# A change to a kernel

A Trainium2 kernel in Tile for eight cores. Each change is traced through the code before it is run; then its result is given, and at the end why.

## The inputs

From the reference program:

~~~python
D_MODEL = 1024
BATCH = 1
SEQ = 4096
DEPTH = 1
D_MIX = D_MODEL
HEAD_DIM = 64
N_HEADS = 8
N_KV_HEADS = 2
Q_PER_KV = N_HEADS // N_KV_HEADS
D_ATTN = N_HEADS * HEAD_DIM
D_KV = N_KV_HEADS * HEAD_DIM
WINDOW = 128
BLOCK = 128
N_GM_GROUPS = 8
GM_GROUP_DIM = 64
D_GM = N_GM_GROUPS * GM_GROUP_DIM
CHUNK = 128
D_IN = D_ATTN + 2 * D_KV + D_ATTN + 3 * D_GM
EPS = 1e-6
NEG_INF = -1e30
kernel_name = "hymba_style_bidir_attn_gmlp_hybrid"
_first_inputs = setup_float32
_narrow_inputs = setup_float32
_drawn_inputs = setup_float32
def setup_float32(seed: int = 0) -> dict:
    key = jax.random.key(0)
    ks = jax.random.split(key, 12)
    f32 = jnp.float32
    x = jax.random.normal(ks[0], (BATCH, SEQ, D_MODEL), f32)
    c = jax.random.normal(ks[1], (BATCH, D_MODEL), f32)
    w_ada = jax.random.normal(ks[2], (DEPTH, D_MODEL, 3 * D_MODEL), f32) * D_MODEL ** -0.5
    b_ada = jax.random.normal(ks[3], (DEPTH, 3 * D_MODEL), f32) * 0.02
    norm_gain = 1.0 + 0.01 * jax.random.normal(ks[4], (DEPTH, D_MODEL), f32)
    w_in = jax.random.normal(ks[5], (DEPTH, D_MODEL, D_IN), f32) * D_MODEL ** -0.5
    q_gain = 1.0 + 0.01 * jax.random.normal(ks[6], (DEPTH, HEAD_DIM), f32)
    k_gain = 1.0 + 0.01 * jax.random.normal(ks[7], (DEPTH, HEAD_DIM), f32)
    sink = jax.random.normal(ks[8], (DEPTH, N_HEADS), f32) * 0.5
    w_s = jax.random.normal(ks[9], (DEPTH, N_GM_GROUPS, CHUNK, CHUNK), f32) * (0.5 * CHUNK ** -0.5)
    b_s = 1.0 + 0.01 * jax.random.normal(ks[10], (DEPTH, N_GM_GROUPS, CHUNK), f32)
    w_out = jax.random.normal(ks[11], (DEPTH, D_MIX, D_MODEL), f32) * D_MIX ** -0.5
    return {"x": x, "c": c, "w_ada": w_ada, "b_ada": b_ada, "norm_gain": norm_gain,
            "w_in": w_in, "q_gain": q_gain, "k_gain": k_gain, "sink": sink,
            "w_s": w_s, "b_s": b_s, "w_out": w_out}
def setup_float32(seed=0):
    import zlib
    import numpy as np
    out = dict(_first_inputs(seed))
    spreads = {}
    factors = {'norm_gain': 8.0, 'q_gain': 8.0, 'k_gain': 8.0, 'sink': 8.0, 'b_s': 8.0}
    for name, (base, spread) in spreads.items():
        noise = np.random.default_rng([zlib.crc32(name.encode()), seed]).standard_normal(out[name].shape)
        drawn = base * np.exp(spread * noise) if base else spread * noise
        out[name] = __import__('jax').numpy.asarray(drawn.astype(out[name].dtype))
    for name, factor in factors.items():
        out[name] = (out[name] * factor).astype(out[name].dtype)
    return out
def setup_float32(seed=0):
    out = dict(_narrow_inputs(seed))
    wider = {'norm_gain': 3.51, 'q_gain': 6.61, 'k_gain': 7.17, 'b_s': 6.65}
    for name, times in wider.items():
        mean = out[name].mean()
        out[name] = (mean + times * (out[name] - mean)).astype(out[name].dtype)
    return out
def setup_float32(seed=0):
    import zlib
    import numpy as np
    out = dict(_drawn_inputs(seed))
    spreads = {}
    factors = {}
    for name, (base, spread) in spreads.items():
        noise = np.random.default_rng([zlib.crc32(name.encode()), seed]).standard_normal(out[name].shape)
        drawn = base * np.exp(spread * noise) if base else spread * noise
        out[name] = __import__('jax').numpy.asarray(drawn.astype(out[name].dtype))
    for name, factor in factors.items():
        out[name] = (out[name] * factor).astype(out[name].dtype)
    return out
def setup_inputs():
    return {k: jnp.asarray(v).astype(jnp.bfloat16) for k, v in setup_float32(0).items()}
~~~

## The kernel

This version passes the check below.

~~~python
import numpy as np
import ml_dtypes
from concourse import bass, mybir
from concourse import replica_groups as rg
BF = mybir.dt.bfloat16
F32 = mybir.dt.float32
AF = mybir.ActivationFunctionType
OP = mybir.AluOpType
AX = mybir.AxisListType
BNP = ml_dtypes.bfloat16
EPS = 1e-6
NEG = -1e30
CORES = ("core_a", "core_b", "hbm")
def input_shard_spec():
    return {"w_ada": (None, None, CORES), "b_ada": (None, CORES)}
def kernel(tc, ins, outs):
    nc = tc.nc
    x, c, w_ada, b_ada = ins["x"], ins["c"], ins["w_ada"], ins["b_ada"]
    norm_gain, w_in = ins["norm_gain"], ins["w_in"]
    q_gain, k_gain, sink = ins["q_gain"], ins["k_gain"], ins["sink"]
    w_s, b_s, w_out = ins["w_s"], ins["b_s"], ins["w_out"]
    out = outs[0]
    qi = np.arange(128)[:, None]
    ki = np.arange(384)[None, :]
    dist = np.abs(ki - 128 - qi).astype(np.float32)
    dist = np.where(dist <= 128, dist, np.float32(1e32)).astype(np.float32)
    dist_c = nc.inline_tensor(dist.astype(BNP))
    ident_c = nc.inline_tensor(np.eye(128).astype(BNP))
    edge = np.zeros((8, 256), np.float32)
    edge[0, :128] = -NEG
    edge[7, 128:] = -NEG
    edge_c = nc.inline_tensor(edge.astype(BNP))
    gsel = np.zeros((8, 3, 128), np.float32)
    for i in range(3):
        gsel[5 + i, i, :] = 1.0
    gsel_c = nc.inline_tensor(gsel.reshape(8, 384))
    pid = nc.sync.partition_id()
    prv = (pid + 7) % 8
    nxt = (pid + 1) % 8
    with (
        tc.sbuf_pool(name="cst", bufs=1) as cst,
        tc.sbuf_pool(name="w2", bufs=2) as w2,
        tc.sbuf_pool(name="w3", bufs=3) as w3,
        tc.psum_pool(name="acc", bufs=3) as pacc,
        tc.psum_pool(name="psc", bufs=2) as psc,
        tc.psum_pool(name="ptr", bufs=2) as ptr,
        tc.psum_pool(name="po", bufs=1) as po,
    ):
        every = cst.tile([8, 384], F32, name="every")
        recv = cst.tile([128, 7, 4, 1024], BF, name="recv")
        with tc.collective(
            replica_groups=[list(range(8))], shared_outs=[every[:], recv[:]], sems=6
        ) as cc:
            negh = cst.tile([128, 8], F32, name="negh")
            nc.vector.memset(negh[:], -0.5)
            warm = w2.tile([128, 512], BF, tag="b1", name="warm")
            nc.vector.memset(warm[:], 0.0)
            wact = cst.tile([128, 8], F32, name="wact")
            nc.scalar.activation(out=wact[:], in_=negh[:], func=AF.Tanh)
            def rsqrt_(dst, src, add):
                n = dst.shape[-1]
                nc.gpsimd.tensor_scalar(out=dst, in0=src, scalar1=add, scalar2=None, op0=OP.add)
                nc.gpsimd.tensor_tensor(out=dst, in0=dst, in1=negh[:, 0:n], op=OP.pow)
            crow = cst.tile([8, 128], BF, name="crow")
            nc.sync.dma_start(out=crow[:], in_=c[0, :].rearrange("(k p) -> k p", p=128))
            ident = cst.tile([128, 128], BF, name="ident")
            nc.scalar.dma_start(out=ident[:], in_=ident_c[:, :])
            wada = [w2.tile([128, 4, 384], BF, tag="pT", name=f"wada{i}") for i in range(2)]
            for i in range(2):
                nc.sync.dma_start(
                    out=wada[i][:],
                    in_=w_ada[0, i * 512 : i * 512 + 512, :].rearrange("(k p) n -> p k n", p=128),
                )
            brow = cst.tile([1, 384], BF, name="brow")
            nc.scalar.dma_start(out=brow[:], in_=b_ada[:, :])
            xt = [None] * 6
            for b in (1, 2, 3, 4, 0, 5):
                xt[b] = cst.tile([128, 1024], BF, name=f"x{b}")
                if b == 0:
                    src = x[0, bass.ds(prv * 512 + 384, 128), :]
                elif b == 5:
                    src = x[0, bass.ds(nxt * 512, 128), :]
                else:
                    src = x[0, bass.ds(pid * 512 + (b - 1) * 128, 128), :]
                nc.sync.dma_start(out=xt[b][:], in_=src)
            stg = cst.tile([10, 128], BF, name="stg")
            nc.scalar.dma_start(out=stg[0:8, :], in_=norm_gain[0, :].rearrange("(k p) -> k p", p=128))
            for i, gsrc in enumerate((q_gain, k_gain)):
                for hh in range(2):
                    nc.scalar.dma_start(out=stg[8 + i : 9 + i, hh * 64 : hh * 64 + 64], in_=gsrc[:, :])
            distf = cst.tile([128, 384], BF, name="distf")
            nc.scalar.dma_start(out=distf[:], in_=dist_c[:, :])
            erow = cst.tile([128, 256], BF, name="erow")
            nc.gpsimd.memset(erow[:], 0.0)
            nc.sync.dma_start(out=erow[0:1, :], in_=edge_c[bass.ds(pid, 1), :])
            sinkb = cst.tile([128, 8], BF, name="sinkb")
            nc.scalar.dma_start(out=sinkb[:], in_=sink[0:1, :].to_broadcast([128, 8]))
            def wload(name, c0, n):
                t = cst.tile([128, 8, n], BF, name=name)
                return t, w_in[0, :, c0 : c0 + n].rearrange("(k p) n -> p k n", p=128)
            wkv, src = wload("wkv", 512, 256)
            nc.sync.dma_start(out=wkv[:], in_=src)
            identf = cst.tile([8, 8], F32, name="identf")
            nc.vector.tensor_copy(out=identf[:], in_=ident[0:8, 0:8])
            wps = po.tile([128, 512], F32, tag="o", name="wps")
            for i in range(10):
                nc.tensor.matmul(wps[:], warm[:, 0:128], warm[:], start=True, stop=True, skip_group_check=True)
            cps = ptr.tile([128, 8], BF, tag="tr", name="cps")
            nc.tensor.transpose(cps[:], crow[:], ident[0:8, 0:8])
            th = cst.tile([128, 8], F32, name="cth")
            nc.scalar.activation(out=th[:], in_=cps[:], func=AF.Tanh, scale=0.5)
            cond = cst.tile([128, 8], BF, name="cond")
            nc.vector.scalar_tensor_tensor(
                out=cond[:], in0=th[:], scalar=1.0, in1=cps[:], op0=OP.add, op1=OP.mult
            )
            aps = ptr.tile([128, 384], F32, tag="tr", name="aps")
            for k in range(8):
                nc.tensor.matmul(
                    aps[0:1, :], cond[:, k : k + 1], wada[k // 4][:, k % 4, :], start=(k == 0), stop=(k == 7)
                )
            mine = cst.tile([1, 384], F32, name="mine")
            nc.vector.scalar_tensor_tensor(
                out=mine[:], in0=aps[0:1, :], scalar=0.5, in1=brow[:], op0=OP.mult, op1=OP.add
            )
            inc = cc.remote_dma_broadcast_einops(
                every[:], mine[:], remote_sem=cc.sems[5], repeat="R p f -> S (R p) f"
            )
            cc.wait_inc(cc.sems[5], inc, acquire=[every[:]])
            def gated(name, c0, n):
                t, src = wload(name, c0, n)
                nc.gpsimd.tensor_copy(out=t[0:1, 0, 0:1], in_=mine[0:1, 0:1])
                nc.sync.dma_start(out=t[:], in_=src)
                return t
            wq = gated("wq", 0, 512)
            wvg = gated("wvg", 1792, 512)
            wga = gated("wga", 768, 512)
            wgg = gated("wgg", 2304, 512)
            wu = gated("wu", 1280, 512)
            ws = cst.tile([128, 8, 128], BF, name="ws")
            nc.gpsimd.tensor_copy(out=ws[0:1, 0, 0:1], in_=mine[0:1, 0:1])
            nc.sync.dma_start(out=ws[:], in_=w_s[0].rearrange("g t s -> t g s"))
            bsb = cst.tile([8, 128], BF, name="bsb")
            nc.sync.dma_start(out=bsb[:], in_=b_s[0])
            gself = cst.tile([8, 384], F32, name="gself")
            nc.sync.dma_start(out=gself[:], in_=gsel_c[:, :])
            wo = cst.tile([128, 8, 1024], BF, name="wo")
            nc.gpsimd.tensor_copy(out=wo[0:1, 0, 0:1], in_=mine[0:1, 0:1])
            nc.sync.dma_start(out=wo[:], in_=w_out[0].rearrange("(k p) n -> p k n", p=128))
            ssx = cst.tile([128, 6], F32, name="ssx")
            rsx = cst.tile([128, 6], F32, name="rsx")
            hT = cst.tile([128, 8, 512], BF, name="hT")
            junk = hT[:].rearrange("p (a b) c -> p a (b c)", b=2)
            own = [pacc.tile([128, 2, 4, 128], BF, tag="acc", name=f"hown{i}") for i in range(3)]
            own.append(po.tile([128, 2, 4, 128], BF, tag="o", name="hown3"))
            hal = [psc.tile([128, 4, 2, 128], BF, tag="sc", name=f"hhal{i}") for i in range(2)]
            for b in (1, 2, 3, 4, 0, 5):
                if b % 2:
                    nc.scalar.activation(
                        out=junk[:, 0, :], in_=xt[b][:], func=AF.Square, accum_out=ssx[:, b : b + 1]
                    )
                else:
                    nc.vector.tensor_tensor_reduce(
                        out=junk[:, 1, :], in0=xt[b][:], in1=xt[b][:], scale=1.0, scalar=0.0,
                        op0=OP.mult, op1=OP.add, accum_out=ssx[:, b : b + 1],
                    )
                rsqrt_(rsx[:, b : b + 1], ssx[:, b : b + 1], 1024 * EPS)
                xh = w2.tile([128, 1024], BF, tag="b2", name=f"xh{b}")
                nc.vector.tensor_scalar(
                    out=xh[:], in0=xt[b][:], scalar1=rsx[:, b : b + 1], scalar2=None, op0=OP.mult
                )
                for k in range(8):
                    if 1 <= b <= 4:
                        dst = own[k // 2][:, k % 2, b - 1, :]
                    else:
                        dst = hal[k // 4][:, k % 4, b // 5, :]
                    nc.tensor.transpose(dst, xh[:, k * 128 : k * 128 + 128], ident[:])
            gps = ptr.tile([128, 10], BF, tag="tr", name="gps")
            nc.tensor.transpose(gps[:], stg[:], ident[0:10, 0:10])
            gcol = cst.tile([128, 10], F32, name="gcol")
            nc.vector.tensor_copy(out=gcol[:], in_=gps[:])
            kg = cst.tile([128, 1], F32, name="kg")
            nc.vector.scalar_tensor_tensor(
                out=kg[:], in0=gcol[:, 8:9], scalar=-8.0, in1=gcol[:, 9:10], op0=OP.mult, op1=OP.mult
            )
            ng32 = cst.tile([128, 8], F32, name="ng32")
            nc.vector.tensor_scalar(out=ng32[:], in0=gcol[:, 0:8], scalar1=32.0, scalar2=None, op0=OP.mult)
            cols = ptr.tile([128, 3, 8], F32, tag="tr", name="cols")
            for t in range(3):
                nc.tensor.transpose(cols[:, t, :], every[:, t * 128 : t * 128 + 128], identf[:])
            ada = cst.tile([128, 24], F32, name="ada")
            nc.vector.tensor_copy(out=ada[:].rearrange("p (r t) -> p t r", t=3), in_=cols[:])
            g32 = cst.tile([128, 8], F32, name="g32")
            nc.vector.scalar_tensor_tensor(
                out=g32[:], in0=ada[:, 8:16], scalar=1.0, in1=ng32[:], op0=OP.add, op1=OP.mult
            )
            hH = cst.tile([128, 8, 256], BF, tag="s4", name="hH")
            for k in range(8):
                sg_, sh_ = g32[:, k : k + 1], ada[:, k : k + 1]
                so = own[k // 2][:, k % 2, :, :].rearrange("p b t -> p (b t)")
                if k % 2 == 0:
                    nc.vector.tensor_scalar(out=hT[:, k, :], in0=so, scalar1=sg_, scalar2=sh_, op0=OP.mult, op1=OP.add)
                else:
                    nc.scalar.activation(out=hT[:, k, :], in_=so, func=AF.Identity, scale=sg_, bias=sh_)
            for k in range(8):
                sg_, sh_ = g32[:, k : k + 1], ada[:, k : k + 1]
                sh = hal[k // 4][:, k % 4, :, :].rearrange("p b t -> p (b t)")
                if k % 2 == 0:
                    nc.scalar.activation(out=hH[:, k, :], in_=sh, func=AF.Identity, scale=sg_, bias=sh_)
                else:
                    nc.vector.tensor_scalar(out=hH[:, k, :], in0=sh, scalar1=sg_, scalar2=sh_, op0=OP.mult, op1=OP.add)
            def hblk(b, k):
                if b == 0:
                    return hH[:, k, 0:128]
                if b == 5:
                    return hH[:, k, 128:256]
                return hT[:, k, (b - 1) * 128 : b * 128]
            nbias = cst.tile([128, 8, 384], BF, name="nbias")
            for h in range(8):
                nc.vector.tensor_scalar(
                    out=nbias[:, h, :], in0=distf[:], scalar1=2.0 ** -(h + 1), scalar2=None, op0=OP.mult
                )
            e0 = cst.tile([128, 128], BF, name="e0")
            nc.gpsimd.memset(e0[:], 0.0)
            nc.gpsimd.memset(e0[0:1, :], 1.0)
            nsink = cst.tile([128, 8], F32, name="nsink")
            nc.vector.tensor_scalar(out=nsink[:], in0=sinkb[:], scalar1=-1.0, scalar2=None, op0=OP.mult)
            kTz = cst.tile([128, 2, 768], BF, name="kTz")
            nc.gpsimd.memset(kTz[64:128, 0, :], 0.0)
            nc.gpsimd.memset(kTz[0:64, 1, :], 0.0)
            vt = cst.tile([128, 6, 128], BF, name="vt")
            ssk = cst.tile([128, 3, 4], F32, name="ssk")
            rk = cst.tile([128, 3, 4], F32, name="rk")
            for pr, (ba, bb) in enumerate(((1, 2), (3, 4), (0, 5))):
                ps = pacc.tile([128, 2, 256], F32, tag="acc", name=f"kv{pr}")
                for i, b in enumerate((ba, bb)):
                    for k in range(8):
                        nc.tensor.matmul(ps[:, i, :], hblk(b, k), wkv[:, k, :], start=(k == 0), stop=(k == 7))
                sq = w2.tile([128, 2, 128], F32, tag="b2", name=f"ksq{pr}")
                nc.scalar.activation(out=sq[:], in_=ps[:, :, 0:128], func=AF.Square)
                nc.vector.tensor_reduce(
                    out=ssk[:, pr, :], in_=sq[:].rearrange("p i (g d) -> p (i g) d", d=64), axis=AX.X, op=OP.add
                )
                rsqrt_(rk[:, pr, :], ssk[:, pr, :], 64 * EPS)
                kh = w2.tile([128, 4, 64], BF, tag="b1", name=f"kh{pr}")
                for i, b in enumerate((ba, bb)):
                    nc.vector.tensor_tensor(
                        out=kh[:, 2 * i : 2 * i + 2, :],
                        in0=ps[:, i, 0:128].rearrange("p (g d) -> p g d", d=64),
                        in1=rk[:, pr, 2 * i : 2 * i + 2].unsqueeze(2).to_broadcast([128, 2, 64]),
                        op=OP.mult,
                    )
                    nc.scalar.activation(out=vt[:, b, :], in_=ps[:, i, 128:256], func=AF.Copy)
                    tp = ptr.tile([128, 128], BF, tag="tr", name=f"ktp{pr}{i}")
                    nc.tensor.transpose(tp[:], kh[:, 2 * i : 2 * i + 2, :].rearrange("p g d -> p (g d)"), ident[:])
                    for g in range(2):
                        nc.vector.tensor_scalar(
                            out=kTz[g * 64 : g * 64 + 64, g, b * 128 : b * 128 + 128],
                            in0=tp[g * 64 : g * 64 + 64, :], scalar1=kg[g * 64 : g * 64 + 64, :],
                            scalar2=None, op0=OP.mult,
                        )
            def proj(b, w, nm):
                ps = pacc.tile([128, 512], F32, tag="acc", name=f"{nm}{b}")
                for k in range(8):
                    nc.tensor.matmul(ps[:], hblk(b + 1, k), w[:, k, :], start=(k == 0), stop=(k == 7))
                return ps
            def rms(b, ps, nm):
                sq = w2.tile([128, 512], F32, tag="b2", name=f"{nm}sq{b}")
                nc.scalar.activation(out=sq[:], in_=ps[:], func=AF.Square)
                ss = w2.tile([128, 8], F32, tag="ss", name=f"{nm}ss{b}")
                r = w2.tile([128, 8], F32, tag="rr", name=f"{nm}rr{b}")
                nc.vector.tensor_reduce(
                    out=ss[:], in_=sq[:].rearrange("p (h d) -> p h d", d=64), axis=AX.X, op=OP.add
                )
                rsqrt_(r[:], ss[:], 64 * EPS)
                return r
            qTs, vns = [None] * 4, [None] * 4
            def q_stage(b):
                ps = proj(b, wq, "q")
                r = rms(b, ps, "q")
                qh = w2.tile([128, 4, 2, 64], BF, tag="b1", name=f"qh{b}")
                for g in range(2):
                    nc.vector.tensor_tensor(
                        out=qh[:, :, g, :],
                        in0=ps[:, g * 256 : g * 256 + 256].rearrange("p (j d) -> p j d", d=64),
                        in1=r[:, g * 4 : g * 4 + 4].unsqueeze(2).to_broadcast([128, 4, 64]),
                        op=OP.mult,
                    )
                tp = ptr.tile([128, 4, 128], BF, tag="tr", name=f"qtp{b}")
                for j in range(4):
                    nc.tensor.transpose(tp[:, j, :], qh[:, j, :, :].rearrange("p g d -> p (g d)"), ident[:])
                qTs[b] = w2.tile([128, 4, 128], BF, tag="qT", name=f"qT{b}")
                nc.scalar.activation(out=qTs[b][:], in_=tp[:], func=AF.Copy)
            def v_stage(b):
                ps = proj(b, wvg, "vg")
                r = rms(b, ps, "v")
                vns[b] = w2.tile([128, 512], BF, tag="vn", name=f"vn{b}")
                nc.vector.tensor_tensor(
                    out=vns[b][:].rearrange("p (h d) -> p h d", d=64),
                    in0=ps[:].rearrange("p (h d) -> p h d", d=64),
                    in1=r[:].unsqueeze(2).to_broadcast([128, 8, 64]),
                    op=OP.mult,
                )
            def silu2(b, w, nm):
                ps = proj(b, w, nm)
                t = w2.tile([128, 512], BF, tag="b1", name=f"th{nm}{b}")
                nc.scalar.activation(out=t[:], in_=ps[:], func=AF.Tanh, scale=0.5)
                sg = w2.tile([128, 512], BF, tag=f"sg{nm}", name=f"sg{nm}{b}")
                nc.vector.scalar_tensor_tensor(
                    out=sg[:], in0=t[:], scalar=1.0, in1=ps[:], op0=OP.add, op1=OP.mult
                )
                return sg
            def scores(b):
                pT = w2.tile([128, 8, 3, 128], BF, tag="pT", name=f"pT{b}")
                mn = w2.tile([128, 8], F32, tag="mn", name=f"mn{b}")
                sm = w2.tile([128, 8], F32, tag="sm", name=f"sm{b}")
                tp = None
                for h in range(8):
                    g, j = h // 4, h % 4
                    ps = psc.tile([128, 384], F32, tag="sc", name=f"sc{b}{h}")
                    edge_ = b in (0, 3)
                    nc.tensor.matmul(
                        ps[:], qTs[b][:, j, :], kTz[:, g, b * 128 : b * 128 + 384],
                        start=True, stop=not edge_, skip_group_check=True,
                    )
                    if edge_:
                        cs = 0 if b == 0 else 256
                        es = 0 if b == 0 else 128
                        nc.tensor.matmul(
                            ps[:, cs : cs + 128], e0[:], erow[:, es : es + 128],
                            start=False, stop=True, skip_group_check=True,
                        )
                    hs = slice(h, h + 1)
                    sc = w3.tile([128, 384], F32, tag="scs", name=f"scs{b}{h}")
                    nc.vector.tensor_tensor_reduce(
                        out=sc[:], in0=ps[:], in1=nbias[:, h, :], scale=1.0, scalar=nsink[:, hs],
                        op0=OP.add, op1=OP.min, accum_out=mn[:, hs],
                    )
                    p = w3.tile([128, 384], BF, tag="p", name=f"p{b}{h}")
                    nc.scalar.activation(
                        out=p[:], in_=sc[:], func=AF.Exp, scale=-1.0, bias=mn[:, hs], accum_out=sm[:, hs]
                    )
                    if h % 2 == 0:
                        tp = ptr.tile([128, 2, 3, 128], BF, tag="tr", name=f"ptp{b}{h}")
                    for kt in range(3):
                        nc.tensor.transpose(tp[:, h % 2, kt, :], p[:, kt * 128 : kt * 128 + 128], ident[:])
                    if h % 2 == 1:
                        nc.scalar.activation(out=pT[:, h - 1 : h + 1, :, :], in_=tp[:], func=AF.Copy)
                es_ = w2.tile([128, 8], F32, tag="es", name=f"es{b}")
                nc.vector.tensor_tensor(out=es_[:], in0=mn[:], in1=nsink[:], op=OP.subtract)
                nc.scalar.activation(out=es_[:], in_=es_[:], func=AF.Exp)
                nc.vector.tensor_tensor(out=sm[:], in0=sm[:], in1=es_[:], op=OP.add)
                rin = w2.tile([128, 8], F32, tag="rin", name=f"rin{b}")
                nc.vector.reciprocal(out=rin[:], in_=sm[:])
                return pT, rin
            def y_T(b, y, nm):
                tp = ptr.tile([128, 4, 128], BF, tag="tr", name=f"ytp{nm}{b}")
                for j in range(4):
                    nc.tensor.transpose(tp[:, j, :], y[:, j * 128 : j * 128 + 128], ident[:])
                yT = w2.tile([128, 4, 128], BF, tag=f"yT{nm}", name=f"yT{nm}{b}")
                nc.scalar.activation(out=yT[:], in_=tp[:], func=AF.Copy)
                return yT
            q_stage(0)
            v_stage(0)
            gp = [pacc.tile([128, 512], F32, tag="acc", name=f"gate{i}") for i in range(2)]
            segs = [(0, 0, 128, 256), (1, 256, 0, 256), (1, 512, 256, 128), (2, 640, 0, 384)]
            for i, o0, c0, n in segs:
                hb, oo = o0 // 512, o0 % 512
                nc.tensor.matmul(
                    gp[hb][:, oo : oo + n], gself[:, i * 128 : i * 128 + 128], every[:, c0 : c0 + n],
                    start=True, stop=True, skip_group_check=True,
                )
            gate = cst.tile([128, 1024], F32, tag="s4", name="gate")
            for i in range(2):
                nc.scalar.activation(out=gate[:, i * 512 : i * 512 + 512], in_=gp[i][:], func=AF.Copy, scale=0.5)
            wsT = cst.tile([128, 8, 128], BF, name="wsT")
            tp = ptr.tile([128, 8, 128], BF, tag="tr", name="wstp")
            for g in range(8):
                nc.tensor.transpose(tp[:, g, :], ws[:, g, :], ident[:])
            nc.scalar.activation(out=wsT[:], in_=tp[:], func=AF.Copy, scale=8.0)
            bps = ptr.tile([128, 8], BF, tag="tr", name="bps")
            nc.tensor.transpose(bps[:], bsb[:], ident[0:8, 0:8])
            bsT = cst.tile([128, 8], F32, name="bsT")
            nc.vector.tensor_copy(out=bsT[:], in_=bps[:])
            ob = []
            for b in range(4):
                pT, rin = scores(b)
                sga = silu2(b, wga, "ga")
                sgg = silu2(b, wgg, "gg")
                ps = proj(b, wu, "u")
                t2 = w2.tile([128, 512], BF, tag="t2", name=f"t2{b}")
                nc.vector.tensor_tensor(out=t2[:], in0=ps[:], in1=sgg[:], op=OP.mult)
                if b < 3:
                    q_stage(b + 1)
                    v_stage(b + 1)
                sv = po.tile([128, 8, 64], F32, tag="o", name=f"sv{b}")
                for g in range(8):
                    nc.tensor.matmul(
                        sv[:, g, :], wsT[:, g, :], vns[b][:, g * 64 : g * 64 + 64],
                        start=True, stop=True, skip_group_check=True,
                    )
                t1 = w2.tile([128, 512], BF, tag="b1", name=f"t1{b}")
                nc.vector.tensor_tensor(
                    out=t1[:].rearrange("p (g e) -> p g e", e=64), in0=sv[:],
                    in1=bsT[:].unsqueeze(2).to_broadcast([128, 8, 64]), op=OP.add,
                )
                ygm = w2.tile([128, 512], BF, tag="y", name=f"ygm{b}")
                nc.vector.tensor_tensor(out=ygm[:], in0=t1[:], in1=t2[:], op=OP.mult)
                yTg = y_T(b, ygm, "g")
                o = po.tile([128, 8, 64], F32, tag="o", name=f"o{b}")
                for h in range(8):
                    g = h // 4
                    for kt in range(3):
                        nc.tensor.matmul(
                            o[:, h, :], pT[:, h, kt, :], vt[:, b + kt, g * 64 : g * 64 + 64],
                            start=(kt == 0), stop=(kt == 2), skip_group_check=True,
                        )
                on = w2.tile([128, 512], BF, tag="b1", name=f"on{b}")
                nc.vector.tensor_tensor(
                    out=on[:].rearrange("p (h d) -> p h d", d=64), in0=o[:],
                    in1=rin[:].unsqueeze(2).to_broadcast([128, 8, 64]), op=OP.mult,
                )
                yat = w2.tile([128, 512], BF, tag="y", name=f"yat{b}")
                nc.vector.tensor_tensor(out=yat[:], in0=on[:], in1=sga[:], op=OP.mult)
                yTa = y_T(b, yat, "a")
                o_ = xt[b + 1]
                for n in range(2):
                    ns = slice(n * 512, n * 512 + 512)
                    ps = pacc.tile([128, 512], F32, tag="acc", name=f"op{b}{n}")
                    for i, k in enumerate((4, 5, 6, 7, 0, 1, 2, 3)):
                        yk = yTg[:, k - 4, :] if k >= 4 else yTa[:, k, :]
                        nc.tensor.matmul(ps[:], yk, wo[:, k, ns], start=(i == 0), stop=(i == 7))
                    og = w2.tile([128, 512], BF, tag="b1", name=f"og{b}{n}")
                    nc.vector.tensor_tensor(out=og[:], in0=ps[:], in1=gate[:, ns], op=OP.mult)
                    nc.vector.tensor_tensor(out=o_[:, ns], in0=og[:], in1=xt[b + 1][:, ns], op=OP.add)
                ob.append(o_)
            pieces = [(0, 0, 1024), (1, 0, 1024), (2, 0, 1024), (3, 0, 512), (3, 512, 512)]
            for arm in tc.SwitchCoreId(engines=[mybir.EngineType.Pool, mybir.EngineType.SP], n=128):
                rank = arm.logical % 8
                root = arm.logical - rank
                if rank == 0:
                    for i, (b, c0, n) in enumerate(pieces):
                        cs = slice(c0, c0 + n)
                        cc.wait_inc(cc.sems[i], 80, acquire=[recv[:, :, b, cs]])
                        nc.sync.dma_start(out=out[0, b * 128 : b * 128 + 128, cs], in_=ob[b][:, cs])
                        nc.sync.dma_start(
                            out=out[0, 512:4096, :].rearrange("(r q p) n -> p r q n", p=128, q=4)[:, :, b, cs],
                            in_=recv[:, :, b, cs],
                        )
                else:
                    src = rg.logical_to_physical_core_id(arm.logical)
                    dst = rg.logical_to_physical_core_id(root)
                    mask = rg.get_dma_mask_from_physical(src, dst)
                    for i, (b, c0, n) in enumerate(pieces):
                        cs = slice(c0, c0 + n)
                        cc.remote_dma(
                            recv[:, rank - 1, b, cs], ob[b][:, cs], remote_sem=cc.sems[i],
                            pid=dst % 8, routing_id=arm.pa.rid, dma_engine_mask=mask,
                        )
~~~

## The check

Each version is built for the chip and then run in the instruction-level simulator with its race detector on. The run must end, and the outputs must be finite and agree with the reference within bounds. A version can fail by a data race, a semaphore race, a deadlock, NaN or inf, wrong values, a read of memory that it has not written, or a refusal by the build. The simulator fills memory that was never written with NaN and refuses most reads of bytes that still belong to an earlier tile. Tile gives a tile its slot at its first write; tiles of one tag take their slots in the order in which the code first writes them, while other ready work may be reordered; a deadlock over slots is found when the kernel is built.

## Change 1, to the kernel above

~~~diff
--- before.py
+++ after.py
@@ -33,7 +33,7 @@
     gsel = np.zeros((8, 3, 128), np.float32)
     for i in range(3):
         gsel[5 + i, i, :] = 1.0
-    gsel_c = nc.inline_tensor(gsel.reshape(8, 384))
+    gsel_c = nc.inline_tensor(gsel.reshape(8, 384).astype(BNP))
     pid = nc.sync.partition_id()
     prv = (pid + 7) % 8
     nxt = (pid + 1) % 8
@@ -41,10 +41,9 @@
         tc.sbuf_pool(name="cst", bufs=1) as cst,
         tc.sbuf_pool(name="w2", bufs=2) as w2,
         tc.sbuf_pool(name="w3", bufs=3) as w3,
-        tc.psum_pool(name="acc", bufs=3) as pacc,
+        tc.psum_pool(name="acc", bufs=4) as pacc,
         tc.psum_pool(name="psc", bufs=2) as psc,
         tc.psum_pool(name="ptr", bufs=2) as ptr,
-        tc.psum_pool(name="po", bufs=1) as po,
     ):
         every = cst.tile([8, 384], F32, name="every")
         recv = cst.tile([128, 7, 4, 1024], BF, name="recv")
@@ -61,21 +60,14 @@
                 n = dst.shape[-1]
                 nc.gpsimd.tensor_scalar(out=dst, in0=src, scalar1=add, scalar2=None, op0=OP.add)
                 nc.gpsimd.tensor_tensor(out=dst, in0=dst, in1=negh[:, 0:n], op=OP.pow)
-            crow = cst.tile([8, 128], BF, name="crow")
-            nc.sync.dma_start(out=crow[:], in_=c[0, :].rearrange("(k p) -> k p", p=128))
             ident = cst.tile([128, 128], BF, name="ident")
             nc.scalar.dma_start(out=ident[:], in_=ident_c[:, :])
+            crow = cst.tile([8, 128], BF, name="crow")
             wada = [w2.tile([128, 4, 384], BF, tag="pT", name=f"wada{i}") for i in range(2)]
-            for i in range(2):
-                nc.sync.dma_start(
-                    out=wada[i][:],
-                    in_=w_ada[0, i * 512 : i * 512 + 512, :].rearrange("(k p) n -> p k n", p=128),
-                )
             brow = cst.tile([1, 384], BF, name="brow")
-            nc.scalar.dma_start(out=brow[:], in_=b_ada[:, :])
-            xt = [None] * 6
-            for b in (1, 2, 3, 4, 0, 5):
-                xt[b] = cst.tile([128, 1024], BF, name=f"x{b}")
+            stg = cst.tile([10, 128], BF, name="stg")
+            xt = [cst.tile([128, 1024], BF, name=f"x{b}") for b in range(6)]
+            def xload(b):
                 if b == 0:
                     src = x[0, bass.ds(prv * 512 + 384, 128), :]
                 elif b == 5:
@@ -83,27 +75,26 @@
                 else:
                     src = x[0, bass.ds(pid * 512 + (b - 1) * 128, 128), :]
                 nc.sync.dma_start(out=xt[b][:], in_=src)
-            stg = cst.tile([10, 128], BF, name="stg")
-            nc.scalar.dma_start(out=stg[0:8, :], in_=norm_gain[0, :].rearrange("(k p) -> k p", p=128))
-            for i, gsrc in enumerate((q_gain, k_gain)):
-                for hh in range(2):
-                    nc.scalar.dma_start(out=stg[8 + i : 9 + i, hh * 64 : hh * 64 + 64], in_=gsrc[:, :])
-            distf = cst.tile([128, 384], BF, name="distf")
-            nc.scalar.dma_start(out=distf[:], in_=dist_c[:, :])
-            erow = cst.tile([128, 256], BF, name="erow")
-            nc.gpsimd.memset(erow[:], 0.0)
-            nc.sync.dma_start(out=erow[0:1, :], in_=edge_c[bass.ds(pid, 1), :])
-            sinkb = cst.tile([128, 8], BF, name="sinkb")
-            nc.scalar.dma_start(out=sinkb[:], in_=sink[0:1, :].to_broadcast([128, 8]))
-            def wload(name, c0, n):
-                t = cst.tile([128, 8, n], BF, name=name)
-                return t, w_in[0, :, c0 : c0 + n].rearrange("(k p) n -> p k n", p=128)
-            wkv, src = wload("wkv", 512, 256)
-            nc.sync.dma_start(out=wkv[:], in_=src)
+            with tc.manual_schedule(engines={mybir.EngineType.SP}):
+                nc.sync.dma_start(out=crow[:], in_=c[0, :].rearrange("(k p) -> k p", p=128))
+                for i in range(2):
+                    nc.sync.dma_start(
+                        out=wada[i][:],
+                        in_=w_ada[0, i * 512 : i * 512 + 512, :].rearrange("(k p) n -> p k n", p=128),
+                    )
+                nc.sync.dma_start(out=brow[:], in_=b_ada[:, :])
+                for b in (1, 2, 3, 4):
+                    xload(b)
+                nc.sync.dma_start(out=stg[0:8, :], in_=norm_gain[0, :].rearrange("(k p) -> k p", p=128))
+                for i, gsrc in enumerate((q_gain, k_gain)):
+                    nc.sync.dma_start(
+                        out=stg[8 + i : 9 + i, :].rearrange("o (r d) -> o r d", r=2),
+                        in_=gsrc[:, :].unsqueeze(1).to_broadcast([1, 2, 64]),
+                    )
             identf = cst.tile([8, 8], F32, name="identf")
             nc.vector.tensor_copy(out=identf[:], in_=ident[0:8, 0:8])
-            wps = po.tile([128, 512], F32, tag="o", name="wps")
-            for i in range(10):
+            wps = ptr.tile([128, 512], F32, tag="tr", name="wps")
+            for i in range(7):
                 nc.tensor.matmul(wps[:], warm[:, 0:128], warm[:], start=True, stop=True, skip_group_check=True)
             cps = ptr.tile([128, 8], BF, tag="tr", name="cps")
             nc.tensor.transpose(cps[:], crow[:], ident[0:8, 0:8])
@@ -126,54 +117,70 @@
                 every[:], mine[:], remote_sem=cc.sems[5], repeat="R p f -> S (R p) f"
             )
             cc.wait_inc(cc.sems[5], inc, acquire=[every[:]])
-            def gated(name, c0, n):
-                t, src = wload(name, c0, n)
-                nc.gpsimd.tensor_copy(out=t[0:1, 0, 0:1], in_=mine[0:1, 0:1])
-                nc.sync.dma_start(out=t[:], in_=src)
-                return t
-            wq = gated("wq", 0, 512)
-            wvg = gated("wvg", 1792, 512)
-            wga = gated("wga", 768, 512)
-            wgg = gated("wgg", 2304, 512)
-            wu = gated("wu", 1280, 512)
-            ws = cst.tile([128, 8, 128], BF, name="ws")
-            nc.gpsimd.tensor_copy(out=ws[0:1, 0, 0:1], in_=mine[0:1, 0:1])
-            nc.sync.dma_start(out=ws[:], in_=w_s[0].rearrange("g t s -> t g s"))
-            bsb = cst.tile([8, 128], BF, name="bsb")
-            nc.sync.dma_start(out=bsb[:], in_=b_s[0])
-            gself = cst.tile([8, 384], F32, name="gself")
-            nc.sync.dma_start(out=gself[:], in_=gsel_c[:, :])
-            wo = cst.tile([128, 8, 1024], BF, name="wo")
-            nc.gpsimd.tensor_copy(out=wo[0:1, 0, 0:1], in_=mine[0:1, 0:1])
-            nc.sync.dma_start(out=wo[:], in_=w_out[0].rearrange("(k p) n -> p k n", p=128))
-            ssx = cst.tile([128, 6], F32, name="ssx")
+            def wload(name, c0, n):
+                t = cst.tile([128, 8, n], BF, name=name)
+                return t, w_in[0, :, c0 : c0 + n].rearrange("(k p) n -> p k n", p=128)
+            with tc.manual_schedule(engines={mybir.EngineType.SP}):
+                wkv, src = wload("wkv", 512, 256)
+                nc.gpsimd.tensor_copy(out=wkv[0:1, 0, 0:1], in_=mine[0:1, 0:1])
+                nc.sync.dma_start(out=wkv[:], in_=src)
+                xload(0)
+                xload(5)
+                erow = cst.tile([128, 256], BF, name="erow")
+                nc.gpsimd.memset(erow[:], 0.0)
+                distf = cst.tile([128, 384], BF, name="distf")
+                sinkb = cst.tile([128, 8], BF, name="sinkb")
+                def wl(name, c0):
+                    t, src = wload(name, c0, 512)
+                    nc.sync.dma_start(out=t[:], in_=src)
+                    return t
+                wq = wl("wq", 0)
+                nc.sync.dma_start(out=distf[:], in_=dist_c[:, :])
+                nc.sync.dma_start(out=sinkb[:], in_=sink[0:1, :].to_broadcast([128, 8]))
+                nc.sync.dma_start(out=erow[0:1, :], in_=edge_c[bass.ds(pid, 1), :])
+                wvg = wl("wvg", 1792)
+                wga = wl("wga", 768)
+                wgg = wl("wgg", 2304)
+                wu = wl("wu", 1280)
+                ws = cst.tile([128, 8, 128], BF, name="ws")
+                nc.sync.dma_start(out=ws[:], in_=w_s[0].rearrange("g t s -> t g s"))
+                bsb = cst.tile([8, 128], BF, name="bsb")
+                nc.sync.dma_start(out=bsb[:], in_=b_s[0])
+                gself = cst.tile([8, 384], BF, name="gself")
+                nc.sync.dma_start(out=gself[:], in_=gsel_c[:, :])
+                wo = cst.tile([128, 8, 1024], BF, name="wo")
+                nc.sync.dma_start(out=wo[:], in_=w_out[0].rearrange("(k p) n -> p k n", p=128))
+            ssx = cst.tile([128, 6, 2], F32, name="ssx")
             rsx = cst.tile([128, 6], F32, name="rsx")
-            hT = cst.tile([128, 8, 512], BF, name="hT")
-            junk = hT[:].rearrange("p (a b) c -> p a (b c)", b=2)
-            own = [pacc.tile([128, 2, 4, 128], BF, tag="acc", name=f"hown{i}") for i in range(3)]
-            own.append(po.tile([128, 2, 4, 128], BF, tag="o", name="hown3"))
-            hal = [psc.tile([128, 4, 2, 128], BF, tag="sc", name=f"hhal{i}") for i in range(2)]
-            for b in (1, 2, 3, 4, 0, 5):
-                if b % 2:
+            hP = [cst.tile([128, 8, 256], BF, name=f"hP{i}") for i in range(3)]
+            PAIRS = ((1, 2), (3, 4), (0, 5))
+            raw = [[pacc.tile([128, 4, 2, 128], BF, tag="acc", name=f"raw{i}{h}") for h in range(2)] for i in range(2)]
+            raw.append([psc.tile([128, 4, 2, 128], BF, tag="sc", name=f"raw2{h}") for h in range(2)])
+            for pr, blks in enumerate(PAIRS):
+                for i, b in enumerate(blks):
                     nc.scalar.activation(
-                        out=junk[:, 0, :], in_=xt[b][:], func=AF.Square, accum_out=ssx[:, b : b + 1]
-                    )
-                else:
+                        out=hP[pr][:, 0:2, :].rearrange("p a b -> p (a b)"), in_=xt[b][:, 0:512],
+                        func=AF.Square, accum_out=ssx[:, b, 0:1],
+                    )
                     nc.vector.tensor_tensor_reduce(
-                        out=junk[:, 1, :], in0=xt[b][:], in1=xt[b][:], scale=1.0, scalar=0.0,
-                        op0=OP.mult, op1=OP.add, accum_out=ssx[:, b : b + 1],
-                    )
-                rsqrt_(rsx[:, b : b + 1], ssx[:, b : b + 1], 1024 * EPS)
-                xh = w2.tile([128, 1024], BF, tag="b2", name=f"xh{b}")
-                nc.vector.tensor_scalar(
-                    out=xh[:], in0=xt[b][:], scalar1=rsx[:, b : b + 1], scalar2=None, op0=OP.mult
-                )
-                for k in range(8):
-                    if 1 <= b <= 4:
-                        dst = own[k // 2][:, k % 2, b - 1, :]
-                    else:
-                        dst = hal[k // 4][:, k % 4, b // 5, :]
-                    nc.tensor.transpose(dst, xh[:, k * 128 : k * 128 + 128], ident[:])
+                        out=hP[pr][:, 2:4, :].rearrange("p a b -> p (a b)"),
+                        in0=xt[b][:, 512:1024], in1=xt[b][:, 512:1024], scale=1.0, scalar=1024 * EPS,
+                        op0=OP.mult, op1=OP.add, accum_out=ssx[:, b, 1:2],
+                    )
+                    nc.gpsimd.tensor_tensor(
+                        out=rsx[:, b : b + 1], in0=ssx[:, b, 0:1], in1=ssx[:, b, 1:2], op=OP.add
+                    )
+                    nc.gpsimd.tensor_tensor(
+                        out=rsx[:, b : b + 1], in0=rsx[:, b : b + 1], in1=negh[:, 0:1], op=OP.pow
+                    )
+                    xh = w2.tile([128, 1024], BF, tag="b2", name=f"xh{b}")
+                    nc.vector.tensor_scalar(
+                        out=xh[:], in0=xt[b][:], scalar1=rsx[:, b : b + 1], scalar2=None, op0=OP.mult
+                    )
+                    for k in range(8):
+                        nc.tensor.transpose(
+                            raw[pr][k // 4][:, k % 4, i, :], xh[:, k * 128 : k * 128 + 128], ident[:]
+                        )
             gps = ptr.tile([128, 10], BF, tag="tr", name="gps")
             nc.tensor.transpose(gps[:], stg[:], ident[0:10, 0:10])
             gcol = cst.tile([128, 10], F32, name="gcol")
@@ -193,27 +200,20 @@
             nc.vector.scalar_tensor_tensor(
                 out=g32[:], in0=ada[:, 8:16], scalar=1.0, in1=ng32[:], op0=OP.add, op1=OP.mult
             )
-            hH = cst.tile([128, 8, 256], BF, tag="s4", name="hH")
-            for k in range(8):
-                sg_, sh_ = g32[:, k : k + 1], ada[:, k : k + 1]
-                so = own[k // 2][:, k % 2, :, :].rearrange("p b t -> p (b t)")
-                if k % 2 == 0:
-                    nc.vector.tensor_scalar(out=hT[:, k, :], in0=so, scalar1=sg_, scalar2=sh_, op0=OP.mult, op1=OP.add)
-                else:
-                    nc.scalar.activation(out=hT[:, k, :], in_=so, func=AF.Identity, scale=sg_, bias=sh_)
-            for k in range(8):
-                sg_, sh_ = g32[:, k : k + 1], ada[:, k : k + 1]
-                sh = hal[k // 4][:, k % 4, :, :].rearrange("p b t -> p (b t)")
-                if k % 2 == 0:
-                    nc.scalar.activation(out=hH[:, k, :], in_=sh, func=AF.Identity, scale=sg_, bias=sh_)
-                else:
-                    nc.vector.tensor_scalar(out=hH[:, k, :], in0=sh, scalar1=sg_, scalar2=sh_, op0=OP.mult, op1=OP.add)
+            for pr in range(3):
+                for k in range(8):
+                    sg_, sh_ = g32[:, k : k + 1], ada[:, k : k + 1]
+                    so = raw[pr][k // 4][:, k % 4, :, :].rearrange("p b t -> p (b t)")
+                    if k in (1, 4, 6):
+                        nc.scalar.activation(out=hP[pr][:, k, :], in_=so, func=AF.Identity, scale=sg_, bias=sh_)
+                    else:
+                        nc.vector.tensor_scalar(
+                            out=hP[pr][:, k, :], in0=so, scalar1=sg_, scalar2=sh_, op0=OP.mult, op1=OP.add
+                        )
             def hblk(b, k):
-                if b == 0:
-                    return hH[:, k, 0:128]
-                if b == 5:
-                    return hH[:, k, 128:256]
-                return hT[:, k, (b - 1) * 128 : b * 128]
+                pr = 2 if b in (0, 5) else (b - 1) // 2
+                i = PAIRS[pr].index(b)
+                return hP[pr][:, k, i * 128 : i * 128 + 128]
             nbias = cst.tile([128, 8, 384], BF, name="nbias")
             for h in range(8):
                 nc.vector.tensor_scalar(
@@ -361,15 +361,17 @@
                 return yT
             q_stage(0)
             v_stage(0)
+            evb = cst.tile([8, 384], BF, name="evb")
+            nc.vector.tensor_copy(out=evb[:], in_=every[:])
             gp = [pacc.tile([128, 512], F32, tag="acc", name=f"gate{i}") for i in range(2)]
             segs = [(0, 0, 128, 256), (1, 256, 0, 256), (1, 512, 256, 128), (2, 640, 0, 384)]
             for i, o0, c0, n in segs:
                 hb, oo = o0 // 512, o0 % 512
                 nc.tensor.matmul(
-                    gp[hb][:, oo : oo + n], gself[:, i * 128 : i * 128 + 128], every[:, c0 : c0 + n],
+                    gp[hb][:, oo : oo + n], gself[:, i * 128 : i * 128 + 128], evb[:, c0 : c0 + n],
                     start=True, stop=True, skip_group_check=True,
                 )
-            gate = cst.tile([128, 1024], F32, tag="s4", name="gate")
+            gate = cst.tile([128, 1024], BF, name="gate")
             for i in range(2):
                 nc.scalar.activation(out=gate[:, i * 512 : i * 512 + 512], in_=gp[i][:], func=AF.Copy, scale=0.5)
             wsT = cst.tile([128, 8, 128], BF, name="wsT")
@@ -392,7 +394,7 @@
                 if b < 3:
                     q_stage(b + 1)
                     v_stage(b + 1)
-                sv = po.tile([128, 8, 64], F32, tag="o", name=f"sv{b}")
+                sv = pacc.tile([128, 8, 64], F32, tag="acc", name=f"sv{b}")
                 for g in range(8):
                     nc.tensor.matmul(
                         sv[:, g, :], wsT[:, g, :], vns[b][:, g * 64 : g * 64 + 64],
@@ -406,7 +408,7 @@
                 ygm = w2.tile([128, 512], BF, tag="y", name=f"ygm{b}")
                 nc.vector.tensor_tensor(out=ygm[:], in0=t1[:], in1=t2[:], op=OP.mult)
                 yTg = y_T(b, ygm, "g")
-                o = po.tile([128, 8, 64], F32, tag="o", name=f"o{b}")
+                o = pacc.tile([128, 8, 64], F32, tag="acc", name=f"o{b}")
                 for h in range(8):
                     g = h // 4
                     for kt in range(3):
~~~

### Trace

1. Hunks in order.
 - `gsel_c`: the DRAM constant becomes bf16.
 - Pools: `acc` goes 3→4 banks and `po` is deleted.
 - Early loads: `crow`, `wada`, `brow`, `xt[1..4]` and `stg` are put on SP inside `tc.manual_schedule`. `stg` rows 8–9 are filled by one broadcast DMA each.
 - `wps` moves to tag `tr`, with 7 matmuls.
 - Weights: only `wkv` keeps the Pool copy from `mine`. The others follow on SP. `distf`, `sinkb` and `erow` move here. `gself` is bf16.
 - Norm: `ssx` becomes [128,6,2], halves are split over ScalarE and VectorE, `hP[0..2]` replaces `hT`/`hH`, and `raw` replaces `own`/`hal`.
 - Modulation loop and `hblk` go by pairs.
 - Gate: new `evb`; `gate` is bf16 without tag `s4`.
 - `sv` and `o` move to tag `acc`.

2. PSUM space. 4 + 2 + 2 = 8 banks, against 3 + 2 + 2 + 1 = 8 before. A `raw` tile is 4·2·128·2 = 2048 bytes, exactly one bank; `sv` and `o` are 8·64·4 = 2048. Eight banks exist, so the banks fit exactly.

3. SBUF space. The sum is near the limit, so it is added in bytes.
 - `cst`, large: `recv` 57344, five 512-wide weights 40960, `wo` 16384, `xt` 12288, `hP` 12288, `nbias` 6144, `wkv` 4096, `kTz` 3072, `ws` 2048, `wsT` 2048, `gate` 2048: 158720.
 - `cst`, medium: `every`, `mine`, `vt` 4608; `brow`, `distf`, `gself`, `evb` 3072; `erow` 512; `ident`, `crow`, `stg`, `bsb`, `e0` 1280: 9472.
 - The small columns come to about 600 before padding; with 32-byte padding, about 740. So `cst` is about 168930.
 - `w2`: `pT` 12288, `b1` 2048, `b2` 4096, eight tags of 2048 (`qT`, `vn`, `sgga`, `sggg`, `t2`, `y`, `yTg`, `yTa`) 16384, six small tags 384: 35200.
 - `w3`: 4608 + 2304 = 6912.
 - The total is about 211040, against about 208 KiB, so about 1.9 KiB is left. The Trainium skill's SBUF page gives 224 KiB less 16 KiB of descriptor scratch; it fits, closely. Any hidden allocation of the collective is not printed.

4. Do names survive the removals? `po` was used by `wps`, `hown3`, `sv` and `o`; all four are replaced. `hT`, `hH`, `junk`, `own` and `hal` have no remaining reader, since `hblk` now indexes `hP`. `wload` is defined before `wkv`. `distf`, `sinkb` and `erow` are written before `nbias`, `nsink` and the edge matmul read them. The memset of all of `erow` precedes its row-0 DMA. Nothing is read unwritten.

5. Can the SP order lock? The first block's DMAs need nothing but their own tiles; `warm` is tag `b1` and `wada` is first in `pT`. In the second block, `wkv`'s DMA waits for `nc.gpsimd.tensor_copy(out=wkv[0:1, 0, 0:1], in_=mine[0:1, 0:1])`, which needs `mine`, hence `wada`, `crow`, `brow` and `ident`. The first three are earlier on SP; `ident` is on the scalar queue. The later loads go to single-slot tiles with no earlier tenant. The graph only points backward. How the manual block treats its two Pool instructions is not printed; they are not of the engine named.

6. The removed gates: did one order a write that now races? The copies into `wq`, `ws` and so on were first writes to bytes that the following DMA overwrote. They guarded no earlier reader. Each DMA's reader still depends on the DMA through its tile, even though DMAs on one queue may complete out of order.

7. `stg` broadcast. The output is `stg[8:9,:]` as [1,2,64]; the source is [1,64] → [1,1,64] → [1,2,64], with a repeated source only. Each destination element is named once. The gain stands twice in the row, exactly as the two old DMAs placed it.

8. Statistics. ScalarE squares columns 0..511 into `hP[pr][:, 0:2, :]` (512 elements), VectorE 512..1023 into rows 2..3. Both outputs are scratch. `scalar=1024 * EPS` is the accumulator's start, as `scalar=nsink` is in `scores`. Pool adds the halves: sum + 1024·EPS, then pow −0.5; `ng32` carries the 32. For b=1, b=2 and b=5 the two columns are distinct. Accumulators are F32, and Pool touches SBUF only. Does the scratch spoil `hP`? Each `hP[pr][:, k, :]` is fully rewritten after the collective; Tile orders those writes after the squares.

9. Transposes and modulation. For pr=0: b=1 goes to i=0, b=2 to i=1, k=0..7 to `raw[0][k//4][:, k%4, i, :]`. Each run is 128 bf16, starting on a 256-byte multiple, so the two-slot word writes land in place. Bank `raw00` is then read by ScalarE for k=1 and VectorE for k=0,2,3; Tile serializes two engines in one bank of a tile. `hblk(0)` gives pair 2 with i=0, `hblk(5)` i=1, `hblk(4)` pair 1 with i=1. These match the writes.

10. Slots of `acc`, in code order: `raw00, raw01, raw10, raw11, kv0, kv1, kv2, q0, vg0, gate0, gate1`, then per b `ga, gg, u, q, vg, sv, o, op0, op1`. Four `raw` tiles live at once fill four slots. Does `kv0` wait on something behind it? It needs `raw00` released by `hP[0]` k=0..3, which needs `g32` and so `cols` in tag `tr`, not `acc`. `kv2` needs `hP[2]`, fed from `psc`. In the loop, `ga` dies at its `sg`, `u` at `t2`, `q` at `qh`, `vg` at `vn`, `sv` at `t1`, `o` at `on`.

11. Cross-tag cycles. `b1` runs `thga, thgg, qh, t1, on, og0, og1`, two slots, one or two live. `vn{b+1}` needs `vn{b-1}`, released by `sv{b-1}`, earlier in both orders. `qT{b+1}` needs `scores(b-1)` done. For b=3 `q` and `vg` are skipped, and `sv3` still follows `u3`. Tag `tr` begins `wps, cps, aps, gps, cols`; `aps` needs `wps` gone, which is written once with no reader. Code order is a legal schedule throughout, so no tag waits on a later one.

12. Gate. `evb` [8,384] is copied by VectorE after the acquired `every`; matmul operands are both bf16, K=8, and the `segs` are unchanged: 256 + 256 + 128 + 384 = 1024 columns. One product per output is nonzero, so `gate` has only bf16 rounding, which the output product `og` already incurs. Values stay close.

13. Weighing. The riskiest new access is `sv` and `o` sharing `acc` with projections and `raw`; the line that closes it is the multiply into `on`, with the `t1` add before it, each freeing its bank before `op` needs more. Remaining doubt lies in the 1.9 KiB of SBUF and the unseen manual scheduling. The forecast is that it passes.

Verdict before the run: it passes the check (chance of passing: 84 in 100).

### Result

The version passed the check.

## Why change 1 passed

A near version was refused by the build:

~~~text
ValueError: Not enough space for pool "w3" with 6.75 kb per partition, max_allocated=0 in MemoryType.SB. There was 6.5 kb per partition left
Pool allocated at kernel.py:51
~~~

From that version to this one:

~~~diff
--- before.py
+++ after.py
@@ -372,5 +372,5 @@
                     start=True, stop=True, skip_group_check=True,
                 )
-            gate = cst.tile([128, 1024], F32, name="gate")
+            gate = cst.tile([128, 1024], BF, name="gate")
             for i in range(2):
                 nc.scalar.activation(out=gate[:, i * 512 : i * 512 + 512], in_=gp[i][:], func=AF.Copy, scale=0.5)
~~~

The place nearest to breaking is SBUF space. Before the change, `hH` and `gate` shared one 4096-byte slot through `tag="s4"`. The change removes `hH`, moves its data into `hP` and gives `gate` its own slot. `hP` takes 3 · 4096 = 12288 bytes, exactly what `hT` (8192) and the shared slot (4096) took, so `gate` is added on top. The smaller `gself` offsets the new `evb`, 768 bytes each.

The near version differs only in `gate = cst.tile([128, 1024], F32, name="gate")`, 4096 bytes per partition. Its message says pool "w3" needs 6.75 kb with 6.5 kb left: 6912 bytes against 6656, short by 256. The line `gate = cst.tile([128, 1024], BF, name="gate")` takes 2048, leaving 8704 for the same pool, a margin of 1792 bytes if the printed figures are exact.

The deciding rule, that a pool must fit in what the earlier ones leave, comes from the message; the SBUF skill page's roughly 208 KiB usable agrees with it. Values stay within the check, since `gate` feeds one product whose result `og` is already bf16.

On a chip. No chip run of this version is shown, and a pass in the simulator leaves that open.

The trace in hindsight. The forecast was right, and step 3 decided it: its listed tiles add up to 211040 bytes against about 208 KiB, leaving about 1.9 KiB. The message implies 1792, so, if exactly 212992 bytes are usable, about 160 bytes lie outside that sum; "about 1.9 KiB" was a fair estimate, and the fit holds. Step 11 is false in "written once with no reader": `for i in range(7)` writes `wps` seven times; it still has no reader. Step 1 is false in "only `wkv` keeps the Pool copy from `mine`": before the change `wkv` was loaded without that copy, so the change adds it to `wkv` and takes it from `wq`, `wvg`, `wga`, `wgg`, `wu`, `ws` and `wo`. Step 5 leaves the manual block's handling of Pool instructions open, and step 3 the collective's own allocation; the pass settles both for this build and simulator run. Step 13 names the `acc` sharing as riskiest, though the tighter margin was the space it mentions as a remaining doubt.

To carry over. When a change takes a tile out of a shared tag in a nearly full SBUF, add the pools up in bytes with the tile's dtype, because the last pool is refused over a few hundred bytes.
